# A change to a kernel

A Trainium2 kernel in raw Bass. Each change is traced through the code before it is run; then its result is given, and at the end why.

## The inputs

From the reference program:

~~~python
D_MODEL = 2048
BATCH = 1
SEQ = 256
DEPTH = 1
MLA_HEADS = 8
QK_NOPE = 128
QK_ROPE = 64
V_HEAD = 128
Q_LORA = 512
KV_LORA = 512
ROPE_THETA = 10000.0
Q_BLOCK = 128
GDN_HEADS = 8
GDN_DK = 128
GDN_DV = 128
CONV_WIDTH = 4
CHUNK = 64
GDN_QK = GDN_HEADS * GDN_DK
GDN_V = GDN_HEADS * GDN_DV
CONV_CH = 2 * GDN_QK + GDN_V
D_FF = ((8 * D_MODEL // 3 + 255) // 256) * 256
EPS = 1e-6
IN_SIZES = (Q_LORA, KV_LORA, QK_ROPE, GDN_QK, GDN_QK, GDN_V, GDN_V, GDN_HEADS, GDN_HEADS, 2 * D_MODEL)
IN_WIDTH = Q_LORA + KV_LORA + QK_ROPE + 2 * GDN_QK + 2 * GDN_V + 2 * GDN_HEADS + 2 * D_MODEL
GRID_W = 64
MIX_WIDTH = D_MODEL
CONV_WIDTH_2 = MIX_WIDTH // 2
NA_HEADS = 16
NA_HEAD_DIM = (MIX_WIDTH - CONV_WIDTH_2) // NA_HEADS
NA_WIDTH = NA_HEADS * NA_HEAD_DIM
CONV_KERNEL = 31
WIN_ROWS_MAX = 8
WIN_COLS = 16
D_FF_2 = 4 * D_MODEL
IN_COLS = 2 * CONV_WIDTH_2 + 3 * NA_WIDTH
RMS_EPS = 1e-6
LN_EPS = 1e-5
NEG_INF = -1e30
_drawn_inputs = setup_inputs
def setup_inputs(seed=0):
    out = dict(first_inputs(seed))
    for name, value in second_inputs(seed + 1).items():
        if name != "x":
            out[name + "_2"] = value
    return out
def setup_inputs(seed=0):
    import zlib
    import numpy as np
    out = dict(_drawn_inputs(seed))
    spreads = {}
    factors = {'b_ada': 4.874,
     'norm_mix': 8.0,
     'norm_ffn': 8.0,
     'q_a_norm': 8.0,
     'kv_a_norm': 8.0,
     'gdn_norm': 8.0,
     'b_dw_2': 4.215,
     'conv_ln_b_2': 7.949,
     'rpb_2': 8.0}
    for name, (base, spread) in spreads.items():
        noise = np.random.default_rng([zlib.crc32(name.encode()), seed]).standard_normal(out[name].shape)
        drawn = base * np.exp(spread * noise) if base else spread * noise
        out[name] = jnp.asarray(drawn.astype(out[name].dtype))
    for name, factor in factors.items():
        out[name] = (out[name] * factor).astype(out[name].dtype)
    return out
~~~

## The kernel

This version passes the check below. Parts that the changes do not touch are left out, as marked.

~~~python
import numpy as np
import concourse.bass as bass
from concourse import mybir
from contextlib import ExitStack
T = 256
NRAW, NHL = 5, 3
LAG, EVLAG = 3, 4
# ... lines 8 to 13 stand in the diff
EARLY, PAIRS = 8, 0
X_AT, ADALN_AT = 2, 13
COLS = {}
_n = 0
for _name, _w in (("c", 16), ("b_ada", 96), ("norm_mix", 16), ("norm_ffn", 16), ("q_a_norm", 4), ("kv_a_norm", 4),
                  ("conv_w", 96), ("gdn_norm", 1), ("final_norm", 16), ("pre_mix", 16), ("post_mix", 16),
                  ("pre_mlp", 16), ("post_mlp", 16), ("w_dw", 248), ("b_dw", 8), ("ln_g", 8), ("ln_b", 8),
# ... lines 21 to 23 left out
NCOLS = _n
CONSTS = {}
_n = 0
for _name, _w in (("ident", 128), ("ones", 128), ("tri", 128), ("ch", 128), ("lm", 768), ("mm", 256), ("nm", 256),
                  ("rot", 128), ("invf", 1), ("slide", 15)):
    CONSTS[_name] = (_n, _w)
    _n += _w
NCONST = _n
def const_array():
# ... lines 33 to 39 left out
    put("ones", 1.0)
# ... lines 41 to 58 left out
def program(nc, xT, pos, cols_d, consts_d, wada, wst, bias_d, out, log):
# ... lines 60 to 65 left out
    add, sub, mult = ALU.add, ALU.subtract, ALU.mult
    ctx = ExitStack()
    with ctx:
# ... lines 69 to 74 left out
        H2 = sb("H2", [128, 16, 512], f32r)
        CO = sb("CO", [128, NCOLS])
        CN = sb("CN", [128, NCONST])
# ... lines 78 to 80 left out
        TE = sb("TE", [128, 3, 256])
        RS = sb("RS", [128, 3, 256])
        SQ = sb("SQ", [128, 2, 256])
        ADA = sb("ADA", [128, 1024])
        X = sb("X", [128, 16, 256])
        B1 = sb("B1", [128, 24, 256])
        B2 = sb("B2", [128, 24, 256])
        B3 = sb("B3", [128, 8, 256])
# ... lines 89 to 108 left out
        def V(fn, *waits):
            return put("dve", fn, waits)
        def A(fn, *waits):
            return put("act", fn, waits)
        def G(fn, *waits):
            return put("pool", fn, waits)
        def P(fn, *waits):
            return put("pe", fn, waits)
# ... lines 117 to 122 left out
        def now():
            return [(e, count[e]) for e in ("pe", "act", "dve", "pool")]
        def col(name, j=0, w=1):
            return CO[:, COLS[name][0] + j:COLS[name][0] + j + w]
        def cn(name, a=0, b=None):
            o, w = CONSTS[name]
            return CN[:, o + a:o + (w if b is None else b)]
# ... lines 130 to 134 left out
            def get(self):
                while not self.idle:
                    force()
                i = self.idle.pop(0)
                return i, self.items[i], self.free[i]
            def release(self, i, *toks):
                self.free[i] = list(toks)
                assert i not in self.idle
                self.idle.append(i)
        tv = Ring([TV[:, i, :] for i in range(4)])
        te = Ring([TE[:, i, :] for i in range(3)])
        lbank = Ring(BANK[0:3])
        mbank = Ring(BANK[3:8])
        tk_cols = D("cols", 16, lambda e: e.dma_start(CO[:, :], cols_d))
# ... lines 149 to 161 left out
        split_tok = {}
# ... lines 163 to 166 left out
        def load_next():
# ... lines 168 to 171 left out
            if kinds[s] == "A":
                src = wada[16 * ADA_ORDER[st["la"] // 16] + st["la"] % 16]
                st["la"] += 1
            else:
                src = wst[st["ll"]]
# ... lines 177 to 179 left out
        def proc_next():
# ... lines 181 to 183 left out
            if kinds[s] == "A":
# ... lines 185 to 197 left out
                if t == 15:
                    o = ADA_ORDER[j]
                    def ev():
                        bi, bk, fr = mbank.get()
                        def mm(e):
                            for q in range(8):
                                r = e.matmul(bk[:, q:q + 1], acc[:, q * 128:q * 128 + 128], cn("ones", 0, 1), start=True, stop=True)
                            return r
# ... lines 206 to 236 left out
        def later(gen, lag=0):
            pending.append([st["tile"] + lag, gen])
# ... lines 239 to 256 left out
        def need(lst, i):
            while lst[i] is None:
                force()
            return lst[i]
        def stagger(gens, width=3):
            active = []
            gens = list(gens)
            while gens or active:
                if gens and len(active) < width:
                    active.append(gens.pop(0))
                for g in list(active):
                    try:
                        next(g)
# ... lines 270 to 283 stand in the diff
                    st["tile"] += 1
                    log.append((wname, kbase + k, n))
# ... lines 286 to 298 stand in the diff
                        feed(u + st["ahead"])
                        flush()
                        yield
                    elif q % 2 == 1:
                        flush()
            if q != 7:
                yield
        def block(H, toks, k0, wname, kbase, n, evac):
            return blocks(H, toks, k0, wname, kbase, [(n, evac)])
        def raw_sum(dst, bk, tok, own, *waits, scale=None, part=None):
            i, t, fr = te.get()
            a = A(lambda e: e.activation(t, bk[:, 256:512], ACT.Copy, scale=1.0 if scale is None else scale), tok, fr)
            yield
            if part is not None:
                a = G(lambda e: e.tensor_tensor(t, t, part[0], add), a, part[1])
                yield
            if scale is None:
                v = V(lambda e: e.tensor_tensor(dst, bk[:, 0:256], t, add), a, *waits)
            else:
                v = V(lambda e: e.scalar_tensor_tensor(dst, bk[:, 0:256], scale, t, mult, add), a, *waits)
            te.release(i, v)
            own[0].release(own[1], v)
            return v
        def split(dst, j, src, tok, *waits, bias=None, scale=None):
            hi, lo = dst[:, j, 0:256], dst[:, j, 256:512]
            if bias is not None:
                a = A(lambda e: e.activation(hi, src, ACT.Identity, bias=bias), tok, *waits)
            else:
                a = A(lambda e: e.activation(hi, src, ACT.Copy, scale=1.0 if scale is None else scale), tok, *waits)
# ... lines 328 to 330 left out
            if scale is not None:
                return V(lambda e: e.scalar_tensor_tensor(lo, src, scale, hi.bitcast(f32), mult, sub), a)
            return V(lambda e: e.tensor_tensor(lo, src, hi.bitcast(f32), sub), a)
        def run_pending():
            while pending:
                force()
        def run(gen):
            for _ in gen:
                pass
        def rsqrt_steps(y, t, src, scale, eps, *waits):
            k = V(lambda e: e.tensor_scalar(t, src, scale, eps, mult, add), *waits)
            yield
            a = A(lambda e: e.activation(y, t, ACT.Ln), k)
            a = A(lambda e: e.activation(y, y, ACT.Exp, scale=-0.5), a)
            yield
            k = V(lambda e: e.tensor_tensor(t, t, y, mult), a)
            k = V(lambda e: e.tensor_tensor(t, t, y, mult), k)
            k = V(lambda e: e.tensor_scalar(t, t, -0.5, 1.5, mult, add), k)
            return V(lambda e: e.tensor_tensor(y, y, t, mult), k)
        def whole(gen):
            while True:
                try:
                    next(gen)
                except StopIteration as end:
                    return end.value
        def rsqrt(*a):
            return whole(rsqrt_steps(*a))
        class Stats:
            def __init__(self, *waits):
# ... lines 360 to 366 stand in the diff
                else:
                    k = G(lambda e: e.tensor_tensor(SQ[:, 1, :], src, src, mult), tok, self.last)
                    k = G(lambda e: e.tensor_tensor(SQ[:, 0, :], SQ[:, 0, :], SQ[:, 1, :], add), k)
                self.last = [k]
# ... lines 371 to 377 stand in the diff
                mbank.release(bi, v)
                return v
            def finish(self, *a, **k):
                return whole(self.finish_steps(*a, **k))
        for _ in range(NRAW):
            load_next()
        tk_consts = D("consts", 16, lambda e: e.dma_start(CN[:, :], consts_d))
# ... lines 385 to 390 stand in the diff
        for i in range(4):
            tk_x = D("x", 16 * i + 16, lambda e, i=i: e.dma_start(X[:, 4 * i:4 * i + 4, :], xT[:, 4 * i:4 * i + 4, :]))
        tk_pos = D("pos", 16, lambda e: e.dma_start(PI, pos.rearrange("(a n) -> a n", a=1).broadcast_to([128, 256])))
        S1 = Stats(tk_x)
        for j in range(16):
            S1.square(X[:, j, :], None)
        for s in range(X_AT, 28):
            proc_next()
        fin = S1.finish_steps(2048, 1e-6)
# ... lines 400 to 404 left out
        rs_tok = whole(fin)
        proc_next()
        COS, SIN = B3[:, 2, :], B3[:, 3, :]
        F = B3[:, 4, :]
        Q = B3[:, 5, :]
        rot_tok = [None]
        def rotary():
            k = V(lambda e: e.tensor_copy(F, PI), tk_pos, tk_consts)
            k = V(lambda e: e.tensor_scalar(F, F, cn("invf"), None, mult), k)
            k = V(lambda e: e.tensor_scalar(Q, F, float(1.0 / (2 * np.pi)), 12582912.0, mult, add), k)
# ... lines 415 to 417 left out
            for bits in (8, 8, 8, 24):
                step = 2.0 ** (np.floor(np.log2(rest)) - bits + 1)
# ... lines 420 to 433 left out
        def adaln(shift, scale, normname, S_tok, xtoks, out, js, *waits):
            a, b = js[0], js[-1] + 1
            m = [need(mod_tok, 2 * c + j // 8) for c in (shift, scale) for j in (a, b - 1)]
            g = V(lambda e: e.scalar_tensor_tensor(SC[:, 32 + a:32 + b], MOD[:, 16 * scale + a:16 * scale + b], 1.0, col(normname, a, b - a), add, mult),
                  m, tk_cols, *waits)
            def one(j):
                i, t, fr = tv.get()
                k = V(lambda e: e.scalar_tensor_tensor(t, X[:, j, :], SC[:, 32 + j:33 + j], RS[:, 0, :], mult, mult),
                      g, S_tok, xtoks[j], fr)
                yield
                out[j] = yield from split(H1, j, t, k, *waits, bias=MOD[:, 16 * shift + j:16 * shift + j + 1])
                tv.release(i, out[j])
            yield from stagger(one(j) for j in js)
        h_tok = [None] * 16
        for n, _ in enumerate(adaln(0, 1, "norm_mix", rs_tok, [tk_x] * 16, h_tok, range(8))):
# ... lines 449 to 476 left out
        def rope(dst, src, tok, *waits):
# ... lines 478 to 481 left out
            v2 = V(lambda e: e.tensor_tensor(dst, src, COS, mult), m, *waits)
# ... lines 483 to 489 left out
        SQS = [Stats(S1.done), None]
# ... lines 491 to 502 left out
        H2_tok = [None] * 16
# ... lines 504 to 515 left out
        qkv_tok = [None] * 24
# ... lines 517 to 549 left out
        def scalars():
# ... lines 551 to 555 left out
            m = P(trba, need(lin_tok, "ba"), fr)
# ... lines 557 to 560 left out
            a1 = A(lambda e: e.activation(m28(BETA), bat[:, :, 0:8], ACT.Sigmoid), k)
            k = V(lambda e: e.tensor_tensor(m28(SPX), bat[:, :, 8:16], col("dt_bias", 0, 8).unsqueeze(1).broadcast_to([128, 2, 8]), add), k)
            k2 = V(lambda e: e.scalar_tensor_tensor(SPE, SPX, -1.0, SPX, mult, ALU.max), k)
            a = A(lambda e: e.activation(SPE, SPE, ACT.Exp, scale=-1.0), k2)
            a = A(lambda e: e.activation(SPE, SPE, ACT.Ln, bias=1.0), a)
            a2 = A(lambda e: e.activation(EA, col("A_log", 0, 8), ACT.Exp), a)
            yield
            k = V(lambda e: e.scalar_tensor_tensor(SPX, SPX, 0.0, SPE, ALU.max, add), a)
            g_tok = V(lambda e: e.scalar_tensor_tensor(m28(GG), m28(SPX), -1.0, EA.unsqueeze(1).broadcast_to([128, 2, 8]), mult, mult), k, a2)
            yield
            bi, bk2, fr = mbank.get()
            def cums(e):
                e.matmul(bk2[:, 0:16], cn("tri"), GG, start=True, stop=True)
                return e.matmul(bk2[:, 16:32], cn("ch"), GG, start=True, stop=True)
            m = P(cums, g_tok, fr)
# ... lines 576 to 578 left out
            mbank.release(bi, k)
            v = V(lambda e: e.tensor_tensor(DK, GL, GC, sub), k)
            a = A(lambda e: e.activation(DK, DK, ACT.Exp), v)
            a = A(lambda e: e.activation(BG, GC, ACT.Exp), a)
# ... lines 583 to 588 stand in the diff
                run(block(H1, h_hi, 8, "w_in", 8, 9 + j, ev_qkv(j)))
# ... lines 590 to 595 stand in the diff
        qn_r = Ring([B2[:, 0, :], B2[:, 1, :]])
        kn_r = Ring([B2[:, 2, :], B2[:, 3, :]])
        qp_r = Ring([B2[:, 4, :], B2[:, 5, :]])
        vt_r = Ring([B2[:, 6 + i, :].rearrange("p (m n) -> p m n", m=2) for i in range(3)])
# ... lines 600 to 605 left out
        def softmax_stages(scores, biasmask, keys, pv):
# ... lines 607 to 613 left out
            def s1(i):
# ... lines 615 to 617 left out
                a = A(lambda e: e.activation(p, p, ACT.Exp, bias=SM[:, c:c + 1], accum_out=SM[:, c + 1:c + 2]), v)
                mst[i].append(a)
            def s2(i):
                pi, p, _, a = mst[i]
# ... lines 622 to 643 left out
        def pipe_step(stages, step, n):
            for s in range(len(stages) - 1, -1, -1):
                i = step - s
                if 0 <= i < n:
                    stages[s](i)
        def token_major(dst, src, k, *waits):
# ... lines 650 to 656 left out
            a = A(lambda e: e.activation(dst, mk[:, 0:256].rearrange("p (m n) -> p m n", m=2), ACT.Copy), m, *waits)
# ... lines 658 to 686 left out
        def mla_scores(i, bk, fr):
# ... lines 688 to 691 left out
            def mm(e):
                e.matmul(bk[:, 0:nk], qn[:, 128 * qb:128 * qb + 128], kn[:, 0:nk], start=True, stop=False)
                return e.matmul(bk[:, 0:nk], qp[o:o + 64, 128 * qb:128 * qb + 128], KPE[o:o + 64, 0:nk], start=False, stop=True)
# ... lines 695 to 703 left out
            return V(lambda e: e.scalar_tensor_tensor(p, ps, SCALE, cn("mm", 128 - 128 * qb, 256), mult, add), m, pf)
        def mla_pv(i, t, a):
# ... lines 706 to 709 left out
            vi, vt, vtok = need(HD, ("v", h))
            def mm(e):
                for q in range(qb + 1):
                    r = e.matmul(bk[:, 128 * qb:128 * qb + 128], vt[:, q, :], t[:, 128 * q:128 * q + 128],
                                 start=(q == 0), stop=(q == qb))
                return r
            m = P(mm, a, vtok, fr if qb == 0 else None)
            if qb == 1:
                vt_r.release(vi, m)
                def out():
                    mo_tok[h] = yield from split(H2, 8 + h, bk[:, 0:256], m)
                    mbank.release(bi, mo_tok[h])
                later(out())
            return m
        def mla_gen():
            stages = softmax_stages(mla_scores, mla_mask, lambda i: 128 * (i % 2 + 1), mla_pv)
            def make(h):
                if h % 2 == 0:
                    yield from block(H2, H2_tok[0:4], 0, "w_uq", 0, 8 + h // 2, ev_qp(("p", h // 2)))
                yield from block(H2, H2_tok[0:4], 0, "w_uq", 0, h, ev_ring(qn_r, ("q", h)))
                yield from block(H2, H2_tok[4:8], 4, "w_ukv", 0, h, ev_ring(kn_r, ("k", h)))
                yield from block(H2, H2_tok[4:8], 4, "w_ukv", 0, 8 + h, ev_vt(("v", h)))
            yield from make(0)
            for step in range(20):
                if step % 2 == 0 and step // 2 < 7:
# ... lines 735 to 744 stand in the diff
            for _ in range(n):
                while fills:
                    try:
                        next(fills[0])
                        break
                    except StopIteration:
                        fills.pop(0)
        def pair(t, i):
            return t[:, i:i + 2, :].rearrange("p a t -> p (a t)")
        KBG, KDEC, VB, AT, LT, CT, MM_, MT = (pair(X, 2 * i) for i in range(8))
        SS, DD, EG, QG, UU = pair(B2, 16), pair(B2, 18), pair(B2, 20), pair(B2, 22), pair(B3, 6)
        cq_read = [H2_tok[7], tk_cos]
# ... lines 757 to 760 left out
        def mask4(name, a=0, b=128, n=4):
            return cn(name, a, b).unsqueeze(1).broadcast_to([128, n, 128])
        def colb(x, hg, m):
            return x[:, 8 * m + 4 * hg:8 * m + 4 * hg + 4].unsqueeze(2).broadcast_to([128, 4, 128])
        def mmn(heads, fn, *waits):
            bi, bk, fr = mbank.get()
            def go(e):
                for n, h in enumerate(heads):
                    r = fn(e, h, bk[:, 128 * n:128 * n + 128])
                return r
            return bi, bk, P(go, fr, *waits)
# ... lines 772 to 774 left out
        SUB = ((0, 1), (2, 3))
        o_tok = [None] * 8
        need(H2_tok, 7)
# ... lines 778 to 807 stand in the diff
            for mt in range(2):
                tt = slice(128 * mt, 128 * mt + 128)
                qk = [qkv_tok[h] for h in hs] + [qkv_tok[8 + h] for h in hs]
                v = V(lambda e, hg=hg, mt=mt: e.tensor_tensor(h4(EG), mask4("tri"), colb(GG, hg, mt), mult), last["EG"], sc_tok)
                bi, bk, fr = mbank.get()
                m = P(lambda e, bk=bk: e.matmul(bk[:, :], cn("ones"), EG, start=True, stop=True), v, fr)
                b4, bk4, m4 = mmn(FULL, lambda e, h, o, hs=hs, tt=tt: e.matmul(o, B1[:, 8 + hs[h], tt], B1[:, 8 + hs[h], tt], start=True, stop=True), qk)
                v2 = V(lambda e, hg=hg, mt=mt: e.tensor_tensor(h4(CT), mask4("ident"), colb(BETA, hg, mt), mult), last["CT"], sc_tok)
                b2, bk2, fr2 = mbank.get()
                m2 = P(lambda e, bk2=bk2: e.matmul(bk2[:, :], cn("ones"), CT, start=True, stop=True), v2, fr2)
                v = V(lambda e, bk=bk, hg=hg, mt=mt: e.tensor_tensor(h4(DD), h4(bk[:, :]), colb(GC, hg, mt), sub), m, last["DD"])
                v = V(lambda e: e.tensor_scalar(DD, DD, 0.0, None, ALU.min), v)
                a = A(lambda e: e.activation(DD, DD, ACT.Exp), v)
                eg_tok = A(lambda e, bk=bk: e.activation(EG, bk[:, :], ACT.Exp), m)
                mbank.release(bi, v, eg_tok)
                dm = V(lambda e: e.tensor_tensor(h4(DD), h4(DD), mask4("tri"), mult), a)
                v = V(lambda e, bk4=bk4: e.tensor_tensor(LT, bk4[:, :], DD, mult), m4, dm, last["LT"])
                mbank.release(b4, v)
                lt_tok = V(lambda e, bk2=bk2: e.tensor_tensor(LT, bk2[:, :], LT, mult), v, m2)
                mbank.release(b2, lt_tok)
# ... lines 828 to 830 left out
                for s in range(2):
                    v = V(lambda e, s=s: e.tensor_tensor(m2h(h2(CT, s)), m2h(h2(LT, s)), mask4("lm", n=2), mult), lt_tok, m2)
                    mt_t[s] = V(lambda e, s=s: e.tensor_tensor(m2h(h2(MT, s)), mask4("ident", n=2), m2h(h2(CT, s)), sub), v, last["MT"])
                    b3, bk3, m3 = mmn(SUB[s], lambda e, h, o: e.transpose(o, hx(MT, h), cn("ident")), mt_t[s])
# ... lines 835 to 937 left out
        x_free = now()
# ... lines 939 to 982 left out
        bi, bk, fr = mbank.get()
        for h in range(8):
            i, t, ft = te.get()
# ... lines 986 to 992 left out
        for h in range(8):
# ... lines 994 to 997 left out
            def one(h, bi, bk, m):
                o = B1[:, h, :]
                v = V(lambda e: e.scalar_tensor_tensor(o, o, col("gdn_norm"), bk[:, 256 * (h % 2):256 * (h % 2) + 256], mult, mult), m)
                if h % 2:
                    mbank.release(bi, v)
                yield
                v = V(lambda e: e.tensor_tensor(o, o, Z[h], mult), v, need(z_tok, h))
                yield
                gdn_tok[h] = yield from split(H2, h, o, v, free2)
            later(one(h, bi, bk, m))
            pump(2)
        while fills:
            pump(1)
        h1_free = ("pe", count["pe"])
        m_tok = [None] * 16
        def ev_yb(j):
            def f(bk, tok, bi):
# ... lines 1015 to 1017 left out
                v = V(lambda e: e.scalar_tensor_tensor(t, GB[j], 1.0, t, add, mult), k, need(gb_tok, j))
                v = V(lambda e: e.tensor_tensor(t, t, YA[j], add), v, need(ya_tok, j))
                yield
                m_tok[j] = yield from split(H1, j, t, v, h1_free, scale=0.5)
                tv.release(i, m_tok[j])
            return f
        for j in range(16):
            run(block(H2, gdn_tok, 0, "w_o_gdn", 0, j, ev_yb(j)))
        x_tok = [None] * 16
        S = Stats(SQS[1].done)
        def ev_res(gate, S, extra):
            def mk(j):
                def f(bk, tok, bi):
                    i, t, fr = tv.get()
                    k = yield from raw_sum(t, bk, tok, bi, fr)
                    yield
                    x_tok[j] = V(lambda e: e.scalar_tensor_tensor(X[:, j, :], t, MOD[:, 16 * gate + j:16 * gate + j + 1], X[:, j, :], mult, add),
# ... lines 1035 to 1041 stand in the diff
        for j in range(16):
            run(block(H1, m_tok, 0, "w_o", 0, j, ev(j)))
        run_pending()
# ... lines 1045 to 1051 stand in the diff
                f_tok = [None] * n
                s0 = 0
                if ci == 0:
                    s0 = first(f_tok)
                for s in range(s0, n):
                    run(up(at + s, s, f_tok))
                h1_last[0] = ("pe", count["pe"])
                for j in range(16):
                    run(block(H2, f_tok, 0, down_name, at, j, ev_down(ci, j)))
# ... lines 1061 to 1064 left out
        def silu_to(dst, src, tok, *waits):
            i, t, fr = te.get()
            a = A(lambda e: e.activation(t, src, ACT.Sigmoid), tok, fr)
            yield
            v = V(lambda e: e.tensor_tensor(dst, src, t, mult), a, *waits)
            te.release(i, v)
# ... lines 1071 to 1098 left out
        S = Stats(Sp.done)
# ... lines 1100 to 1122 left out
        Sp = S
        r_tok = {"r1": None, "r12": None}
# ... lines 1125 to 1134 left out
            r_tok["r12"] = V(lambda e: e.tensor_tensor(R12, R1, RS[:, 0, :], mult), v)
        later(norms2(), 12)
        b2_free = ffn_end
        UP = B1[:, 0:9, :].rearrange("p a t -> p (a t)")[:, 0:8 * 286].rearrange("p (j n) -> p j n", j=8)
        pad_tok = V(lambda e: e.memset(UP, 0.0), b2_free)
        CA = [B1[:, 9 + j, :] for j in range(8)]
# ... lines 1141 to 1147 left out
        for ring in (qn_r, kn_r, vt_r, ptr, pr):
            ring.free = [b2_free for _ in ring.items]
        mst.clear()
        HD.clear()
        u_tok, a2_tok = [None] * 8, [None] * 8
        def scaled_sum(dst, bk, tok, bi, *waits):
            k = yield from raw_sum(dst, bk, tok, bi, *waits)
            yield
            return V(lambda e: e.tensor_tensor(dst, dst, R12, mult), k, need(r_tok, "r12"))
        def e_a(j):
            def f(bk, tok, bi):
                a2_tok[j] = yield from scaled_sum(UP[:, j, 15:271], bk, tok, bi, pad_tok)
            return f
        def e_g(j):
            def f(bk, tok, bi):
                i, t, fr = tv.get()
                k = yield from scaled_sum(t, bk, tok, bi, fr)
# ... lines 1165 to 1172 stand in the diff
        cat_tok = [None] * 16
        def conv_gen():
            n = 0
            for j in range(8):
# ... lines 1177 to 1183 stand in the diff
                    if n % CONV_STEP == 0:
                        yield
                conv_tok[j] = k
            bi, bk, fr = mbank.get()
            def sums(e):
                for j in range(8):
                    r = e.matmul(bk[:, 0:256], cn("ones"), CA[j], start=(j == 0), stop=(j == 7))
                return r
            m = P(sums, conv_tok[7], fr)
            k = V(lambda e: e.tensor_scalar(MEAN, bk[:, 0:256], 1.0 / 1024, None, mult), m, b2_free)
            mbank.release(bi, k)
            S = Stats(Sp.done)
            yield
            for _ in xg:
                yield
            for j in range(8):
                conv_tok[j] = V(lambda e, j=j: e.tensor_tensor(CA[j], CA[j], MEAN, sub), k, m)
                S.square(CA[j], conv_tok[j])
                yield
# ... lines 1203 to 1209 stand in the diff
                v = V(lambda e: e.scalar_tensor_tensor(t, CA[j], col("ln_g", j), RS[:, 0, :], mult, mult), r, fr)
                v = V(lambda e: e.tensor_scalar(t, t, col("ln_b", j), 0.5, add, mult), v)
                yield
                q, y, fy = te.get()
                a = A(lambda e: e.activation(y, t, ACT.Tanh), v, fy)
                yield
                v = V(lambda e: e.scalar_tensor_tensor(t, y, 1.0, t, add, mult), a)
                te.release(q, v)
                yield
                cat_tok[j] = yield from split(H2, j, t, v, b2_free)
                tv.release(i, cat_tok[j])
# ... lines 1221 to 1227 stand in the diff
            for j in range(16):
                x_tok[j] = V(lambda e, j=j: e.scalar_tensor_tensor(X[:, j, :], X[:, j, :], col("final_norm", j), R1, mult, mult), need(r_tok, "r1"), u_tok2[j], acc2[0], x_tok[j])
                yield
        xg = xs_gen()
        for j in range(8):
            for _ in block(H1, u_tok2, 0, "w_in2", 0, j, e_a(j)):
                next(cg, None)
            for _ in block(H1, u_tok2, 0, "w_in2", 0, 8 + j, e_g(j)):
                next(cg, None)
                if j:
                    next(xg, None)
        b_use = [b2_free] * 4
        bm_tok = {}
        def load_bias(i):
            s = i % 4
            d = D(f"b{s}", 16 * (i // 4 + 1), lambda e: e.dma_start(BB[s], bias_d[i]), b_use[s])
            bm_tok[i] = G(lambda e: e.tensor_tensor(BB[s], BB[s], cn("nm"), add), d)
# ... lines 1245 to 1250 left out
            return f
        def e_v(key):
            HD[key] = None
# ... lines 1254 to 1259 stand in the diff
                tv.release(i, m)
                HD[key] = (vi, vt, a)
            return f
        def na_scores(i, bk, fr):
            h, qb = divmod(i, 2)
            o = 64 * (h % 2)
            (qi, qn, qt), (ki, kn, kt) = need(HD, ("q", h // 2)), need(HD, ("k", h // 2))
            m = P(lambda e: e.matmul(bk[:, 0:256], qn[o:o + 64, 128 * qb:128 * qb + 128], kn[o:o + 64, :], start=True, stop=True), qt, kt, fr)
# ... lines 1268 to 1271 left out
        def na_mask(i, p, ps, m, pf):
            s = i % 4
            v = V(lambda e: e.scalar_tensor_tensor(p, ps, 0.125, BB[s], mult, add), m, pf, bm_tok[i])
# ... lines 1275 to 1278 left out
        def na_pv(i, t, a):
# ... lines 1280 to 1284 left out
            vi, vt, vtok = need(HD, ("v", h // 2))
            def mm(e):
                for q in range(2):
                    r = e.matmul(bk[o:o + 64, 128 * qb:128 * qb + 128], vt[:, q, o:o + 64], t[:, 128 * q:128 * q + 128],
                                 start=(q == 0), stop=(q == 1))
                return r
            m = P(mm, a, vtok, fr if i % 4 == 0 else None)
            if i % 4 == 3:
                vt_r.release(vi, m)
                j = 8 + h // 2
                def out():
                    cat_tok[j] = yield from split(H2, j, bk[:, 0:256], m, b2_free)
                    mbank.release(bi, cat_tok[j])
                later(out())
            return m
        def make2(j):
            for b, ev in ((16, e_r(qn_r, ("q", j))), (24, e_r(kn_r, ("k", j))), (32, e_v(("v", j)))):
                yield from block(H1, u_tok2, 0, "w_in2", 0, b + j, ev)
        for i in range(3):
            load_bias(i)
        stages = softmax_stages(na_scores, na_mask, lambda i: 256, na_pv)
# ... lines 1306 to 1328 stand in the diff
                    k = yield from raw_sum(t, bk, tok, bi, fr)
                    yield
# ... lines 1331 to 1339 stand in the diff
        rs_tok = S.finish(2048, 1e-6, now())
        Sp = S
        def post(name, rs_tok, then):
            def one(j):
                k = V(lambda e: e.scalar_tensor_tensor(Y[j], Y[j], col(name, j), RS[:, 0, :], mult, mult), rs_tok)
# ... lines 1345 to 1351 stand in the diff
        def to_mlp(j):
# ... lines 1353 to 1366 stand in the diff
            def e1(bk, tok, bi):
                q, t, fr = tv.get()
                k = yield from raw_sum(t, bk, tok, bi, fr)
                yield
                v = V(lambda e: e.scalar_tensor_tensor(t, t, 0.0, RS[:, 0, :], ALU.max, mult), k, need(r_tok, "rx"))
                v = V(lambda e: e.tensor_tensor(t, t, t, mult), v)
                yield
                f_tok[s] = yield from split(H2, s, t, v, h2_free[0])
                tv.release(q, f_tok[s])
            return [(i, e1)]
        def up2(i, s, f_tok):
            yield from blocks(H1, h_tok, 0, "w_up2", 0, up2_outs(i, s, f_tok))
        def first2(f_tok):
            run(blocks(H1, h_tok, 0, "w_up2", 0, [o for i in range(5) for o in up2_outs(i, i, f_tok)]))
            return 5
        def evd2(ci, j):
# ... lines 1383 to 1389 stand in the diff
        assert st["tile"] == N_TILES, st
        assert st["proc"] == len(kinds) and not pending
        block_ = ctx.enter_context(nc.Block())
        def play(name, e):
            seen = {}
            for fn, waits, inc in queue[name]:
                need = {}
                for s, v in waits:
                    need[s] = max(need.get(s, 0), v)
                for s, v in need.items():
# ... lines 1400 to 1403 left out
                if inc is None:
# ... lines 1405 to 1408 left out
        def _(e):
# ... lines 1410 to 1412 left out
        def _(e):
            play("act", e)
        @block_.vector
        def _(e):
            play("dve", e)
        @block_.gpsimd
        def _(e):
            play("pool", e)
        @block_.tensor
        def _(e):
            play("pe", e)
def kernel(**inp):
# ... lines 1425 to 1427 left out
    I = {k: np.asarray(v) for k, v in inp.items()}
# ... lines 1429 to 1477 left out
    wst = nc.dram_tensor("wst_dram", (N_TILES // 8, 128, 1024), mb.dt.float32, kind="ExternalInput").ap()
# ... lines 1479 to 1489 left out
~~~

## The check

Each version is built for the chip and then run in the instruction-level simulator with its race detector on. The run must end, and the outputs must be finite and agree with the reference within bounds. A version can fail by a data race, a semaphore race, a deadlock, NaN or inf, wrong values, a read of memory that it has not written, or a refusal by the build. The simulator fills memory that was never written with NaN and refuses most reads of bytes that still belong to an earlier tile. The race detector takes semaphore waits and drains, with what follows from them, as order. Queue order serves between TensorE's matmuls and transposes, except in the row-tile case below; on another engine it does not order a compute instruction's write after an earlier compute instruction's read, whatever the distance. It also counts as data races, when nothing orders them, two engines on one PSUM bank and 32-partition quadrant, reads included; two matmuls from different row tiles of one tiling mode into one bank and quadrant; and two Pool instructions in which different Q7 cores both read or both write the same 16 partitions, the cores being counted from each operand's start partition. A wait on an engine's compute instruction covers its earlier compute instructions. Most reads of SBUF or PSUM bytes last written under another tensor's name are refused, padding included.

## Change 1, to the kernel above

~~~diff
--- before.py
+++ after.py
@@ -8,6 +8,7 @@
 AHEAD0, EVLAG0 = 2, 4
 N_TILES = 6864
 N_ADA = 192
+WOUT_ORDER = [8, 9, 10, 11, 12, 13, 14, 0, 1, 2, 3, 4, 5, 6, 7, 15]
 ADA_START = 30
 ADA_ORDER = (2, 0, 3, 1, 4, 5, 6, 7, 8, 9, 10, 11)
 HALF_BLOCKS = 22
@@ -270,14 +271,14 @@
                     except StopIteration:
                         active.remove(g)
                 yield
-        def blocks(H, toks, k0, wname, kbase, outs):
+        def blocks(H, toks, k0, wname, kbase, outs, order=None):
             K = len(toks)
             banks = []
             for g in range(len(outs)):
                 ring = lbank if g < 3 else mbank
                 bi, bk, fr = ring.get()
                 banks.append(((ring, bi), bk, fr))
-            for k in range(K):
+            for c, k in enumerate(order or range(K)):
                 for g, (n, evac) in enumerate(outs):
                     own, bk, fr = banks[g]
                     t = st["tile"]
@@ -286,13 +287,13 @@
                     u, q = divmod(t, 8)
                     if q == 0:
                         feed(u)
-                    def mm(e, k=k, u=u, q=q, bk=bk):
+                    def mm(e, k=k, c=c, u=u, q=q, bk=bk):
                         hh = HI[:, u % NHL, q * 128:q * 128 + 128]
                         ll = LO[:, u % NHL, q * 128:q * 128 + 128]
-                        e.matmul(bk[:, :], hh, H[:, k0 + k, :], start=(k == 0), stop=False, skip_group_check=True)
-                        return e.matmul(bk[:, 256:512], ll, H[:, k0 + k, 0:256], start=False, stop=(k == K - 1), skip_group_check=True)
-                    tok = P(mm, split_tok[u], need(toks, k), fr if k == 0 else None)
-                    if k == K - 1:
+                        e.matmul(bk[:, :], hh, H[:, k0 + k, :], start=(c == 0), stop=False, skip_group_check=True)
+                        return e.matmul(bk[:, 256:512], ll, H[:, k0 + k, 0:256], start=False, stop=(c == K - 1), skip_group_check=True)
+                    tok = P(mm, split_tok[u], need(toks, k), fr if c == 0 else None)
+                    if c == K - 1:
                         later(evac(bk, tok, own), st["evlag"])
                     if q == 7:
                         unit_pe[u] = tok
@@ -360,7 +361,12 @@
                 self.last = list(waits)
                 self.first = True
                 self.done = None
-            def square(self, src, tok):
+                self.tail = None
+            def square(self, src, tok, final=False):
+                if final:
+                    self.tail = A(lambda e: e.activation(SQ[:, 1, :], src, ACT.Square), tok, self.last)
+                    self.last = self.last + [self.tail]
+                    return self.tail
                 if self.first:
                     k = G(lambda e: e.tensor_tensor(SQ[:, 0, :], src, src, mult), tok, self.last)
                     self.first = False
@@ -371,7 +377,12 @@
                 return k
             def finish_steps(self, n, eps, *waits, y=None):
                 bi, bk, fr = mbank.get()
-                m = P(lambda e: e.matmul(bk[:, 0:256], cn("ones"), SQ[:, 0, :], start=True, stop=True), self.last, fr)
+                def mm(e):
+                    r = e.matmul(bk[:, 0:256], cn("ones"), SQ[:, 0, :], start=True, stop=self.tail is None)
+                    if self.tail is not None:
+                        r = e.matmul(bk[:, 0:256], cn("ones"), SQ[:, 1, :], start=False, stop=True)
+                    return r
+                m = P(mm, self.last, fr)
                 self.done = m
                 yield
                 v = yield from rsqrt_steps(RS[:, 0, :] if y is None else y, RS[:, 1, :], bk[:, 0:256], 1.0 / n, eps, m, *waits)
@@ -385,6 +396,7 @@
         PI = B3[:, 1, :].bitcast(i32)
         k = A(lambda e: e.activation(SC[:, 16:32], col("c", 0, 16), ACT.Sigmoid), tk_cols)
         c_tok = V(lambda e: e.tensor_tensor(SC[:, 0:16], SC[:, 16:32], col("c", 0, 16), mult), k)
+        dw_tok = V(lambda e: e.tensor_scalar(col("w_dw", 0, 248), col("w_dw", 0, 248), 0.5, None, mult), tk_cols)
         cw_tok = V(lambda e: e.tensor_scalar(col("conv_w", 0, 96), col("conv_w", 0, 96), 0.5, None, mult), tk_cols)
         for s in range(X_AT):
             proc_next()
@@ -583,6 +595,37 @@
             yield
             lin_tok["sc"] = V(lambda e: e.tensor_tensor(BG, BG, BETA, mult), a, a1)
         lin_tok["sc"] = None
+        l2_tok = [None, None]
+        rs_read = [None]
+        def l2norm(hg):
+            order = [(b + 4 * hg + i, n + i) for i in range(4) for b, n in ((8, 4), (0, 0))]
+            while qkv_tok[order[0][0]] is None:
+                yield
+            bi, bk, fr = mbank.get()
+            for c, (j, n) in enumerate(order):
+                while qkv_tok[j] is None:
+                    yield
+                i, t, ft = te.get()
+                a = A(lambda e, j=j, t=t: e.activation(t, B1[:, j, :], ACT.Square), qkv_tok[j], ft)
+                yield
+                m = P(lambda e, c=c, n=n, t=t, bk=bk: e.matmul(bk[0:8, 0:256], cn("slide", 7 - n, 15 - n), t, start=(c == 0), stop=(c == 7)), a, fr)
+                te.release(i, m)
+            yield
+            need(H2_tok, 7)
+            r = yield from rsqrt_steps(RS[0:8, 0, :], RS[0:8, 1, :], bk[0:8, 0:256], 1.0, 1e-6, m, H2_tok[7], rs_read[0])
+            mbank.release(bi, r)
+            for n in range(0, 8, 2):
+                bi, bk, fr = mbank.get()
+                m = P(lambda e, n=n, bk=bk: [e.matmul(bk[:, 256 * q:256 * q + 256], CN[0:8, n + q:n + q + 1].broadcast_to([8, 128]), RS[0:8, 0, :],
+                                                      start=True, stop=True) for q in range(2)][-1], r, fr)
+                rs_read[0] = m
+                yield
+                for q in range(2):
+                    j = (0 if n < 4 else 8) + 4 * hg + n % 4 + q
+                    qkv_tok[j] = V(lambda e, n=n, q=q, j=j, bk=bk: e.scalar_tensor_tensor(
+                        B1[:, j, :], B1[:, j, :], 128.0 ** -0.5 if n < 4 else 1.0, bk[:, 256 * q:256 * q + 256], mult, mult), m)
+                mbank.release(bi, qkv_tok[j])
+            l2_tok[hg] = qkv_tok[j]
         n = 0
         for h in range(4):
             for j in (8 + h, h, 16 + h):
@@ -590,6 +633,8 @@
                 n += 1
                 if n == 1:
                     later(scalars())
+                    later(l2norm(0))
+                    later(l2norm(1))
         SCALE = 192.0 ** -0.5
         pr = Ring([B2[:, 11 + i, :] for i in range(4)])
         ptr = Ring([B2[:, 9, :], B2[:, 10, :]])
@@ -735,10 +780,12 @@
                     yield from make(step // 2 + 1)
                 pipe_step(stages, step, 16)
                 yield
+        fa_done = []
         def fill_a():
             for h in range(4, 8):
                 for j in (8 + h, h, 16 + h):
                     yield from block(H1, h_tok, 0, "w_in", 0, 9 + j, ev_qkv(j))
+            fa_done.append(True)
             yield from mla_gen()
         fills = [fill_a()]
         def pump(n=1):
@@ -778,30 +825,11 @@
         sc_tok = need(lin_tok, "sc")
         cq_read = [H2_tok[7], tk_cos]
         last = {n: cq_read for n in ("KBG", "KDEC", "VB", "AT", "LT", "CT", "MM", "MT", "SS", "DD", "EG", "QG", "UU")}
-        rs_read = [H2_tok[7]]
         for hg in range(2):
             hs = [4 * hg + h for h in range(4)]
-            bi, bk, fr = mbank.get()
-            for n in range(8):
-                j = (hs[n] if n < 4 else 8 + hs[n - 4])
-                i, t, ft = te.get()
-                a = A(lambda e, j=j, t=t: e.activation(t, B1[:, j, :], ACT.Square), need(qkv_tok, j), ft)
-                m = P(lambda e, n=n, t=t, bk=bk: e.matmul(bk[0:8, 0:256], cn("slide", 7 - n, 15 - n), t, start=(n == 0), stop=(n == 7)), a, fr)
-                te.release(i, m)
-            r = rsqrt(RS[0:8, 0, :], RS[0:8, 1, :], bk[0:8, 0:256], 1.0, 1e-6, m, rs_read)
-            mbank.release(bi, r)
-            for n in range(8):
-                j = (hs[n] if n < 4 else 8 + hs[n - 4])
-                if n % 2 == 0:
-                    bi, bk, fr = mbank.get()
-                    m = P(lambda e, n=n, bk=bk: [e.matmul(bk[:, 256 * q:256 * q + 256], CN[0:8, n + q:n + q + 1].broadcast_to([8, 128]), RS[0:8, 0, :],
-                                                          start=True, stop=True) for q in range(2)][-1], r, fr)
-                    rs_read = [m]
-                qkv_tok[j] = V(lambda e, n=n, j=j, bk=bk: e.scalar_tensor_tensor(
-                    B1[:, j, :], B1[:, j, :], 128.0 ** -0.5 if n < 4 else 1.0, bk[:, 256 * (n % 2):256 * (n % 2) + 256], mult, mult), m)
-                if n % 2:
-                    mbank.release(bi, qkv_tok[j])
-                    pump(1)
+            while hg == 1 and not fa_done:
+                pump(1)
+            need(l2_tok, hg)
             for h in hs:
                 need(qkv_tok, 16 + h)
             s_tok = [V(lambda e, s=s: e.memset(h2(SS, s), 0.0), last["SS"]) for s in range(2)]
@@ -1035,7 +1063,7 @@
                                  k, extra, need(mod_tok, 2 * gate + j // 8), x_tok[j])
                     tv.release(i, x_tok[j])
                     if S is not None:
-                        S.square(X[:, j, :], x_tok[j])
+                        S.square(X[:, j, :], x_tok[j], final=(j == 15 and gate == 2))
                 return f
             return mk
         ev = ev_res(2, S, tk_x2)
@@ -1045,7 +1073,7 @@
         rs_tok = S.finish(2048, 1e-6)
         Sp = S
         h_tok = [None] * 16
-        run(adaln(3, 4, "norm_ffn", rs_tok, x_tok, h_tok, range(16), now()))
+        later(adaln(3, 4, "norm_ffn", rs_tok, x_tok, h_tok, range(16), now()))
         def ffn(cuts, up, first, down_name, ev_down):
             at = 0
             for ci, n in enumerate(cuts):
@@ -1165,8 +1193,7 @@
                 yield
                 a = A(lambda e: e.activation(t, t, ACT.Tanh, scale=0.5), k)
                 yield
-                v = V(lambda e: e.scalar_tensor_tensor(UP[:, j, 15:271], t, 1.0, UP[:, j, 15:271], add, mult), a, need(a2_tok, j))
-                u_tok[j] = V(lambda e: e.tensor_scalar(UP[:, j, 15:271], UP[:, j, 15:271], 0.5, None, mult), v)
+                u_tok[j] = V(lambda e: e.scalar_tensor_tensor(UP[:, j, 15:271], t, 1.0, UP[:, j, 15:271], add, mult), a, need(a2_tok, j))
                 tv.release(i, u_tok[j])
             return f
         conv_tok = [None] * 8
@@ -1177,7 +1204,7 @@
                 while u_tok[j] is None:
                     yield
                 o = COLS["w_dw"][0] + 31 * j
-                k = V(lambda e, j=j, o=o: e.tensor_scalar(CA[j], UP[:, j, 0:256], CO[:, o:o + 1], col("b_dw", j), mult, add), u_tok[j], b2_free)
+                k = V(lambda e, j=j, o=o: e.tensor_scalar(CA[j], UP[:, j, 0:256], CO[:, o:o + 1], col("b_dw", j), mult, add), u_tok[j], b2_free, dw_tok)
                 for i in range(1, 31):
                     k = V(lambda e, i=i, j=j, o=o: e.scalar_tensor_tensor(CA[j], UP[:, j, i:i + 256], CO[:, o + i:o + i + 1], CA[j], mult, add), k)
                     n += 1
@@ -1203,7 +1230,7 @@
             for _ in range(4):
                 yield
             r = yield from S.finish_steps(1024, 1e-5, need(r_tok, "r12"))
-            ln["S"] = S
+            SY.last = [S.done]
             yield
             def one(j):
                 i, t, fr = tv.get()
@@ -1221,7 +1248,7 @@
             for j in range(8):
                 later(one(j))
                 yield
-        ln = {}
+        SY = Stats()
         CONV_STEP = 3
         cg = conv_gen()
         def xs_gen():
@@ -1254,6 +1281,7 @@
             def f(bk, tok, bi):
                 i, t, fr = tv.get()
                 k = yield from scaled_sum(t, bk, tok, bi, fr)
+                yield
                 yield
                 vi, vt, vf = vt_r.get()
                 m, a = yield from token_major(vt, t, k, vf)
@@ -1306,23 +1334,30 @@
         for _ in make2(0):
             next(cg, None)
         step = 0
-        for j in range(1, 9):
-            gen = make2(j) if j < 8 else iter(())
-            for _ in range(6 if j < 8 else 4 + 4):
+        for j in range(1, 8):
+            gen = make2(j)
+            for _ in range(6):
                 next(gen, None)
                 next(cg, None)
-                if step < 4 * j or j == 8:
+                if step < 4 * j:
                     pipe_step(stages, step, 32)
                     step += 1
             run(gen)
-        run(cg)
+        def drain():
+            for s in range(step, 36):
+                pipe_step(stages, s, 32)
+                yield
+        later(drain())
+        later(cg)
         Y = [B2[:, i, :] for i in range(16)]
-        y_free = now()
+        y_free = []
         y_tok = [None] * 16
-        S = Stats(ln["S"].done)
+        S = SY
         def ev_y(ci, j, last):
             def f(bk, tok, bi):
                 if ci == 0:
+                    if not y_free:
+                        y_free.extend(now())
                     y_tok[j] = yield from raw_sum(Y[j], bk, tok, bi, y_free)
                 else:
                     i, t, fr = tv.get()
@@ -1331,9 +1366,9 @@
                     y_tok[j] = V(lambda e: e.tensor_tensor(Y[j], Y[j], t, add), k, y_tok[j])
                     tv.release(i, y_tok[j])
                 if last:
-                    S.square(Y[j], y_tok[j])
+                    S.square(Y[j], y_tok[j], final=(j == 15))
             return f
-        run(blocks(H2, cat_tok, 0, "w_out2", 0, [(j, ev_y(0, j, True)) for j in range(5)]))
+        run(blocks(H2, cat_tok, 0, "w_out2", 0, [(j, ev_y(0, j, True)) for j in range(5)], WOUT_ORDER))
         for j in range(5, 16):
             run(block(H2, cat_tok, 0, "w_out2", 0, j, ev_y(0, j, True)))
         run_pending()
@@ -1345,7 +1380,7 @@
                 yield
                 x_tok[j] = V(lambda e: e.tensor_tensor(X[:, j, :], X[:, j, :], Y[j], add), k, x_tok[j])
                 yield from then(j)
-            run(stagger(one(j) for j in range(16)))
+            return stagger(one(j) for j in range(16))
         S = Stats(Sp.done)
         h1_free = ("pe", count["pe"])
         h_tok = [None] * 16
@@ -1353,14 +1388,15 @@
             S.square(X[:, j, :], x_tok[j])
             yield
             h_tok[j] = yield from split(H1, j, X[:, j, :], x_tok[j], h1_free, scale=col("pre_mlp", j))
-        post("post_mix", rs_tok, to_mlp)
+        later(post("post_mix", rs_tok, to_mlp))
         Sp = S
         r_tok["rx"] = None
         def norm_x():
+            need(h_tok, 15)
             r_tok["rx"] = yield from Sp.finish_steps(2048, 1e-6, x_tok[15])
             S.last = [Sp.done]
         later(norm_x(), 56)
-        y_free = now()
+        y_free = []
         h2_free = [now()]
         S = Stats()
         def up2_outs(i, s, f_tok):
@@ -1383,7 +1419,7 @@
             return ev_y(ci, j, ci == 3)
         ffn((16, 16, 16, 16), up2, first2, "w_down2", evd2)
         rs_tok = S.finish(2048, 1e-6, now())
-        post("post_mlp", rs_tok, lambda j: iter(()))
+        run(post("post_mlp", rs_tok, lambda j: iter(())))
         toks = x_tok
         for i in range(4):
             tk = D("out", 16 * i + 16, lambda e, i=i: e.dma_start(out[:, 4 * i:4 * i + 4, :], X[:, 4 * i:4 * i + 4, :]), toks[4 * i + 3])
~~~

### Trace

1. The hunks, in order.
 - `WOUT_ORDER`: a permutation of 0..15.
 - `blocks`: an `order` argument; `start`, `stop`, `fr` and the evacuation now follow the position `c`.
 - `Stats`: a `tail`; with `final` the ACT engine squares into SQ[:,1,:], and `finish_steps` adds a second matmul over it.
 - `dw_tok`: halves `w_dw` in CO.
 - `l2norm`: a deferred generator using te slots, one mbank bank at a time, RS[0:8] and B1. The inline version is removed, and `fa_done` and `need(l2_tok, hg)` are added.
 - `ev_res`: `final` at j=15 with gate 2.
 - adaln(3,4): deferred.
 - `e_g`: the 0.5 multiply is removed; the first convolution op waits on `dw_tok`.
 - `SY`: replaces `ln["S"]`.
 - `e_v`: one more yield.
 - `drain()` and `cg`: deferred; `y_free` is taken lazily.
 - `ev_y`: `final` at j=15; the first w_out2 call, for outputs 0 to 4, uses the new order.
 - `post`: returns its stagger. post_mix is queued with `later`, and post_mlp is run.
 - `norm_x`: starts with `need(h_tok, 15)`.

2. `blocks`. With WOUT_ORDER, c=0 gives k=8, c=7 gives k=0 and c=15 gives k=15. The start flag falls at c=0, on the first matmul into the bank, over all 512 columns. The second matmul, on columns 256:512, accumulates. The stop flag and the evacuation fall at c=15. Does the weight tile match the activation tile? The log records `kbase + k`, and the operand is `H[:, k0 + k, :]`, so both use k. Without an order, c equals k. This closes.

3. `Stats` tail. At j=15 `self.last` is [k14], the Pool add that read SQ[:,1,:]. The ACT square waits on it, then `self.last` becomes [k14, tail]. The matmul pair waits on both. The first has start=True and the second start=False, in one bank on the same columns, so `first_mm` clears once, as the Trainium skill's PSUM page describes. All operands are in SBUF except the PSUM output. This closes.

4. `dw_tok`. Tanh(x/2) gives (t+1)·a, which is twice the gated value, and the taps are halved once. The bias `b_dw` is not scaled. The padding is zero. The first tap op waits on `dw_tok`, and later DVE taps follow through k. The values agree.

5. `l2norm`. The order for hg=0 is j = 8,0,9,1,10,2,11,3 with n = 4,0,5,1,6,2,7,3. Start is at c=0 and stop at c=7, and the window `slide` 7-n..15-n selects row n. The second group's rsqrt waits on `rs_read[0]`, the last broadcast matmul of the first group if that group got there first. Both are staggered alike, and hg=1 needs heads 4 to 7, which are produced later. `qkv_tok[j]` for q=0 is covered by the q=1 DVE token. The `hg` loop itself reads a group's heads in B1 only after `need(l2_tok, hg)`. No failure appears in these lines.

6. adaln(3,4) deferred. It receives `rs_tok`, `x_tok`, `h_tok` and `now()` as arguments, evaluated at the call. Its body names `need`, `tv`, `SC`, `MOD` and `H1`. Rebinding `h_tok` afterwards does not affect it, because `out` is a parameter. This closes.

7. `SY`. It starts with last=[] and gets `[S.done]` in `conv_gen` before any `one(j)` produces `cat_tok[j]`. The w_out2 evacuations follow all of `cat_tok[0..7]`, so the first Y square sees that wait. `y_free` is filled at the first evacuation, once every `cat_tok` exists. This closes.

8. post_mix deferred. Which names does its body read late? `rs_tok` and `then` are parameters. `to_mlp` however does `S.square(X[:, j, :], x_tok[j])` with S taken from the enclosing `program`. The sequence of statements is:
 - `S = Stats(Sp.done)`, call it SA, with last=[SY's matmul] and first=True;
 - `later(post("post_mix", rs_tok, to_mlp))`;
 - `Sp = S`, so Sp is SA;
 - `later(norm_x(), 56)`;
 - `S = Stats()`, call it SB, with last=[].
`later` is one append of the generator and runs nothing. No tile passes before SB is bound. Before the change, `run` executed all sixteen squares while S was still SA.

9. The first trips by hand. During `first2` a flush or `need(h_tok, 0)` starts the stagger. For j=0 the call is SB.square: `self.first` is True, so Pool writes SQ[:,0,:] = X0². For j=1..15 Pool adds into the same buffer, and SB.last ends as [k15]. SA.square is never called, so SA.last stays [SY.done].

10. `norm_x` next. After 56 tiles it calls `need(h_tok, 15)`, which only drives the build-time generators. Then `Sp.finish_steps` issues the matmul over SQ[:,0,:] with `self.last, fr`, that is SY's old PE token and the bank's release. The `x_tok[15]` argument goes to `rsqrt_steps`, after the matmul. So there is no explicit wait on the Pool add k15 that writes SQ[:,0,:].

11. Does another route order it? `h_tok[15]` is a DVE token that waits on ACT and DVE work; the square is a side branch on Pool that nothing in `split` waits for. The remaining route would be a `split_tok` from Pool, and the lines that split weights are left out. The weights of unit u + ahead are processed by `feed(u + ahead)`, units before their use, so even a Pool split already waited on by PE near tile 56 would tend to precede the last squares, which come as the stagger ends. The printed lines give PE no token at or after k15. The Pool write and the PE read are therefore unordered.

12. A second effect: `norm_x` sets `S.last = [Sp.done]` on SB, but SB.first is already False. The ci=3 calls from `ev_y` for j=0 to 14 then take the adding branch: Y0² is added onto sum X², and the post_mlp norm divides by the root of mean(X²+Y²). That gives finite but wrong values at the end.

13. The faults, ranked. The unordered SQ[:,0,:] access comes first in the run and is visible to the race detector. The polluted final statistic follows and shows only in the comparison; it would be the failure if an unseen split happened to order the Pool adds. The forecast is a data race between Pool's squares and the TensorE read in `norm_x`.

Verdict before the run: it fails with a data race (chance of passing: 4 in 100).

### Result

The version failed with a data race.

~~~text
RaceCondition: Single-core race (core 0)
WRITE(SQ) without proper synchronization with prior op READ(SQ) which is PE instruction #10548, but this WRITE is only synchronized with PE instructions through #10547.
Prior Instruction I-25831 :  PE Matmult wait:S[s_pe]>=5248 out=[dt.float32@BK7_set:[[512, 128], [1, 256]]] in=[dt.float32@SQ_set:[[512, 128], [1, 256]], dt.float32@CN_set+128:[[1936, 128], [1, 128]]] start_tensor_calc=True stop_tensor_calc=True tile_size=(128, 128) tile_position=(0, 0)  update:S[s_pe]++1
Current Instruction I-14210 :  PL TensorTensor wait:S[s_dve]>=2588 out=[dt.float32@SQ_set:[[512, 128], [1, 256]]] in=[dt.float32@X_set:[[4096, 128], [1, 256]], dt.float32@X_set:[[4096, 128], [1, 256]]] op=AluOpType.mult  update:S[s_pool]++1
~~~

## Trying a fix

Steps 8 to 10 found it. PE #10548 is `norm_x`'s tail-less matmul, waiting only on `s_pe`>=5248, likely SY's `done`. Pool's `mult` is SB's first square of X, synchronized only through #10547. `to_mlp` must keep the `Stats` that `norm_x` finishes; binding it at definition does.

~~~diff
--- before.py
+++ after.py
@@ -1385,5 +1385,5 @@
         h1_free = ("pe", count["pe"])
         h_tok = [None] * 16
-        def to_mlp(j):
+        def to_mlp(j, S=S):
             S.square(X[:, j, :], x_tok[j])
             yield
~~~

All sixteen squares now go to the object that `norm_x` finishes: the first waits on SY's `done`, and the matmul waits on the last Pool add, issued before `h_tok[15]` is set. SB stays untouched until the last Y squares, so the final sum is clean too. The new Pool wait adds no build-time cycle. The remaining risk is a second fault in the later instructions, which the first run never reached, or in the final values. Chance of passing: 85 in 100.

The patched version passed the check.

The run confirms that the patched version is free of the race and that its values hold; it was not run on a chip. The patch cures the fault: `S=S` sends the squares of X to the object that `norm_x` finishes, and `post_mix` stays deferred. No part of the change is given up, and the added wait is one that the sum needs. The try's "SB stays untouched" holds for the squares only: `norm_x` sets SB's `last` before the last Y squares. `norm_x` still reads `S` and `Sp` late. The line `S = Stats()` after its `later` gives it the `S` whose `last` it has to set, and no printed line rebinds either name after that. No run tested another hunk alone.

## Why change 1 failed

The deciding rule is the check's: between two engines only waits and drains, with what follows from them, give order, and a wait that stops one instruction short of the earlier read does not order the write after it. Before the change, `run` finished all sixteen squares while `S` was still the object later kept as `Sp`, so the first square waited for the previous statistic's matmul and the finish waited for the last square.

A chip would be harmed: by the code, the matmul does not wait for X's squares and can read the leftover sum of the squares of `Y[0]` to `Y[14]`, giving a wrong `rx` (not run).

The trace in hindsight. The forecast was right, and by the real cause. Step 8 decided it (late-bound `S`), with step 9 and the missing wait of step 10.

Step 10 is false in "After 56 tiles it calls": by the message, zero tiles lie between, as the covered instruction is #10547 and the read #10548, while each tile issues two matmuls. Step 11's speculation about a Pool split "near tile 56" falls with it; it rested on left-out lines. The trace weighed the last add k15; the reported pair is the first square against the read.

Step 12's second fault, Y squares added onto X's, follows from the code (not run). The patched version lacks it, since the squares of X no longer reach SB. The patched version also keeps the deferred `adaln` of step 6 and passed with it.

To carry over. When a change turns an immediate `run` of a generator into `later`, list each outer name its body reads late and check whether a following statement rebinds it; an accumulator object so swapped loses both its writes and its waits.
